# A change to a kernel

A Trainium2 kernel in Tile for eight cores. Each change is traced through the code before it is run; then its result is given, and at the end why.

## The inputs

From the reference program:

~~~python
D_MODEL = 1024
BATCH = 1
SEQ = 1024
DEPTH = 1
N_META = 16
D_CONV = D_MODEL
CONV_WIDTH = 31
N_HEADS = 8
HEAD_DIM = 128
N_KV_HEADS = 2
N_IDX_HEADS = 8
IDX_DIM = 64
TOPK_MAX = 256
D_FF = 2816
FFN_CONV_WIDTH = 3
ROPE_THETA = 10000.0
Q_BLOCK = 128
EPS = 1e-6
META_BONUS = 1e30
COLS = (
    2 * D_CONV,
    N_HEADS * HEAD_DIM,
    N_KV_HEADS * HEAD_DIM,
    N_KV_HEADS * HEAD_DIM,
    N_IDX_HEADS * IDX_DIM,
    IDX_DIM,
    N_IDX_HEADS,
    2 * D_MODEL,
)
D_IN_PROJ = sum(COLS)
kernel_name = "hybrid_conformer_dsa_gated_block"
_drawn_inputs = setup_float32
def setup_float32(seed: int = 0) -> dict:
    key = jax.random.key(0)
    ks = jax.random.split(key, 20)
    f32 = jnp.float32
    def nrm(k, shape, scale):
        return jax.random.normal(k, shape, f32) * scale
    def gain(k, shape):
        return 1.0 + 0.05 * jax.random.normal(k, shape, f32)
    return {
        "x": jax.random.normal(ks[0], (BATCH, SEQ, D_MODEL), f32),
        "meta_tokens": nrm(ks[1], (N_META, D_MODEL), 1.0),
        "mix_norm_g": gain(ks[2], (DEPTH, D_MODEL)),
        "w_in": nrm(ks[3], (DEPTH, D_MODEL, D_IN_PROJ), D_MODEL ** -0.5),
        "conv_ln_g": gain(ks[4], (DEPTH, D_CONV)),
        "conv_ln_b": nrm(ks[5], (DEPTH, D_CONV), 0.01),
        "conv_dw_w": nrm(ks[6], (DEPTH, CONV_WIDTH, D_CONV), CONV_WIDTH ** -0.5),
        "conv_dw_b": nrm(ks[7], (DEPTH, D_CONV), 0.01),
        "conv_pw_out": nrm(ks[8], (DEPTH, D_CONV, D_MODEL), D_CONV ** -0.5),
        "attn_w_o": nrm(ks[9], (DEPTH, N_HEADS * HEAD_DIM, D_MODEL), (N_HEADS * HEAD_DIM) ** -0.5),
        "w_merge_out": nrm(ks[10], (DEPTH, D_MODEL, D_MODEL), D_MODEL ** -0.5),
        "ffn_norm_g": gain(ks[11], (DEPTH, D_MODEL)),
        "ffn_up": nrm(ks[12], (DEPTH, D_MODEL, 2 * D_FF), D_MODEL ** -0.5),
        "ffn_dw_w": nrm(ks[13], (DEPTH, FFN_CONV_WIDTH, 2 * D_FF), FFN_CONV_WIDTH ** -0.5),
        "ffn_dw_b": nrm(ks[14], (DEPTH, 2 * D_FF), 0.01),
        "ffn_down": nrm(ks[15], (DEPTH, D_FF, D_MODEL), D_FF ** -0.5),
        "final_norm_g": gain(ks[16], (D_MODEL,)),
    }
def setup_float32(seed=0):
    import zlib
    import numpy as np
    out = dict(_drawn_inputs(seed))
    spreads = {}
    factors = {'conv_ln_g': 2.789, 'conv_ln_b': 8.0, 'conv_dw_b': 8.0, 'ffn_dw_b': 8.0}
    for name, (base, spread) in spreads.items():
        noise = np.random.default_rng([zlib.crc32(name.encode()), seed]).standard_normal(out[name].shape)
        drawn = base * np.exp(spread * noise) if base else spread * noise
        out[name] = __import__('jax').numpy.asarray(drawn.astype(out[name].dtype))
    for name, factor in factors.items():
        out[name] = (out[name] * factor).astype(out[name].dtype)
    return out
def setup_inputs():
    return {k: jnp.asarray(v).astype(jnp.bfloat16) for k, v in setup_float32(0).items()}
~~~

## The kernel

This version passes the check below. Parts that the changes do not touch are left out, as marked.

~~~python
import numpy as np
import ml_dtypes
from concourse.libnrt import PhysicalAddress, get_dma_mask_from_physical, logical_to_physical_core_id
from concourse import mybir
import concourse.bass as bass
AF = mybir.ActivationFunctionType
ALU = mybir.AluOpType
AX = mybir.AxisListType
F32 = mybir.dt.float32
I32 = mybir.dt.int32
BF = mybir.dt.bfloat16
GROUPS = [list(range(8))]
AXES = ("core_a", "core_b", "hbm")
D = 1024
S = 1024
NM = 16
DFF = 2816
EPS = 1e-6
NEG = -1e30
NB = 9
NW = 6
NE = 8
# ... lines 23 to 25 left out
LAG = 6
GQ = (2, 3, 4, 5)
ON_ACT = (2, 4, 5, 6)
TOPK = 256
def input_shard_spec():
    return {
        "x": (None, AXES, None),
        "conv_dw_w": (None, None, AXES),
        "conv_dw_b": (None, AXES),
    }
def _bf(a):
    return np.ascontiguousarray(np.asarray(a, np.float32).astype(ml_dtypes.bfloat16))
# ... lines 38 to 89 left out
def kernel(tc, ins, outs):
    nc = tc.nc
    T = {k: nc.inline_tensor(v, name="tab_" + k) for k, v in _tables().items()}
    w_in = ins["w_in"][0]
    def kview(w):
        return w.rearrange("(k p) c -> p k c", p=128)
    from contextlib import ExitStack
    with ExitStack() as es:
        P = es.enter_context(tc.sbuf_pool(name="pers", bufs=1))
        W = es.enter_context(tc.sbuf_pool(name="wts", bufs=NW))
        PS = es.enter_context(tc.psum_pool(name="ps", bufs=1))
        es_e = ExitStack()
        E = es_e.enter_context(tc.sbuf_pool(name="early", bufs=1))
        L = es_e.enter_context(tc.sbuf_pool(name="late", bufs=1))
        def b1(dt=F32):
            return PS.tile([128, 512 if dt == F32 else 1024], dt, tag="b1", bufs=4, name="b1")
        def b2():
            return PS.tile([128, 1024], F32, tag="b2", bufs=2, name="b2")
        KEEP = {"mats", "ft", "dwT", "gfb", "ki_all", "kv_all", "hT_all", "ga_rx", "gb_rx", "c_rx", "hb_rx",
                "sTb", "h3", "rs", "sg2", "fo", "fs", "warm", "sel", "hb_tx", "vA", "lnh", "xT", "kTm", "vm"}
        LATE = {"csq", "ls", "zc", "zT", "mb", "qT", "vb", "osb", "oT", "mix", "att", "ssq", "sT", "sg2", "rs", "lmeta",
                "qm", "ml", "m8", "mp", "mpT", "pm", "pmT"}
        def SYNC():
            return mybir.DependencyInfo(mybir.DependencyClass.Sync, mybir.DependencyReason.DATA)
        def follow(later, earlier):
            tc.add_manual_dep(later.ins, earlier.ins.name,
                              mybir.DependencyInfo(mybir.DependencyClass.NoSync, mybir.DependencyReason.DATA),
                              reason="issue order")
        def pt(shape, dt, name):
            return (P if name in KEEP else L if name in LATE else E).tile(shape, dt, name=name)
        mm = nc.tensor.matmul
        V, A, G = nc.vector, nc.scalar, nc.gpsimd
        ET = mybir.EngineType
# ... lines 123 to 127 left out
        def load(dst, src, lag=2, dep=None):
            i = nc.sync.dma_start(out=dst, in_=src)
            if len(big) >= lag:
                tc.add_manual_dep(i.ins, big[-lag].ins.name, SYNC(), reason="pace")
            if dep is not None:
                tc.add_manual_dep(i.ins, dep.ins.name, SYNC(), reason="order")
            big.append(i)
        def wtile(shape, pool=None, tag="w", bufs=None):
            t = (pool or W).tile([128, 4096], BF, tag=tag, name="w", **({"bufs": bufs} if bufs else {}))
            n = int(np.prod(shape[1:]))
            v = t[:, 0:n]
            if len(shape) == 3:
                return v.rearrange("p (a b) -> p a b", a=shape[1])
            return v.rearrange("p (a b c) -> p a b c", a=shape[1], b=shape[2])
# ... lines 142 to 151 left out
        w_qi = E.tile([128, 8, 584], BF, tag="bg", name="w_qi")
        nc.sync.dma_start(out=w_qi[:, :, 512:584], in_=wi[:, :, 4096:4168])
        mats = pt([128, 6, 128], BF, "mats")
        A.dma_start(out=mats[:], in_=T["mats"][:, :, :])
# ... lines 156 to 159 left out
        A.dma_start(out=cs[:, 2:4, 16:144], in_=T["cs"][:, 2:4, bass.ds(pid_a * 128 + 16, 128)])
# ... lines 161 to 169 left out
        dummy = E.tile([128, 512], BF, tag="xs", bufs=2, name="dummy")
# ... lines 171 to 173 left out
        def heat(n, first=False):
            ps = b1()
            d = dummy[:] if first else mats[:, 0:4, :].rearrange("p a b -> p (a b)")
            for _ in range(n):
                mm(ps[:], lhsT=d[:, 0:128], rhs=d, start=True, stop=True)
        def rows(v):
            return v.flatten().rearrange("(r c) -> r c", c=128)
# ... lines 181 to 192 left out
        wk4 = E.tile([128, 512], BF, tag="sg", bufs=2, name="wk4")
        V.memset(wk4[0:36, :], 0.0)
        wk4 = wk4[:].rearrange("v (g p c) -> v g p c", g=4, p=4)
        brow = E.tile([128, 512], BF, tag="sa", bufs=2, name="brow")
# ... lines 197 to 203 left out
        TPC = (0, 1024, 4168, 5192)
        def load_tp(i, dep=None):
            load(w_tp[:, :, i, :], wi[:, :, bass.ds(pid * 128 + TPC[i], 128)], dep=dep)
# ... lines 207 to 220 left out
        def send(i, dst, src, **kw):
            incs[i] = cc.remote_dma_broadcast_einops(dst, src, remote_sem=cc.sems[i], **kw)
        def recv(i, dst):
            cc.wait_inc(cc.sems[i], incs[i], acquire=[dst])
# ... lines 225 to 228 left out
        junk = [E.tile([128, 1072], BF, tag="s2", bufs=4, name="junk")[:, 0:D] for _ in range(2)]
        hh = [E.tile([128, 1072], BF, tag="s2", bufs=4, name="hh")[:, 0:D] for _ in range(2)]
# ... lines 231 to 241 left out
        for half in range(2):
# ... lines 243 to 246 left out
            if half:
                for k in range(4):
                    A.activation(hT[:, 4 + k, 16:144], tp[:, k * 128:k * 128 + 128], AF.Identity,
                                 scale=gmix[:, 4 + k:5 + k])
            else:
                V.tensor_tensor(hT[:, 0:4, 16:144], tp[:, 0:512].rearrange("p (k n) -> p k n", k=4),
                                gmix[:, 0:4].unsqueeze(2).to_broadcast([128, 4, 128]), ALU.mult)
# ... lines 254 to 256 left out
        def rope(ps, reps, fin, split=False):
            m = reps * 128
            xs = E.tile([128, 512], BF, tag="xs", bufs=2, name="xs")
# ... lines 260 to 263 left out
            t1 = E.tile([128, 512], BF, tag="t1", bufs=2, name="t1")
            t2 = E.tile([128, 512], BF, tag="t2", bufs=3, name="t2")
            def v3(a):
                return a[:, 0:m].rearrange("p (r n) -> p r n", r=reps)
# ... lines 268 to 275 left out
        def rope_p(ps, n, w, c0, out):
            m = n * w
            def v3(a):
                return a[:, 0:m].rearrange("p (r n) -> p r n", r=n)
# ... lines 280 to 283 left out
            t2 = E.tile([128, 512], BF, tag="t2", bufs=3, name="t2")
# ... lines 285 to 289 left out
            G.tensor_tensor(v3(t2), v3(t2), sb, ALU.mult)
            G.tensor_tensor(out, out, v3(t2), ALU.add)
            yield
        ki_own = pt([128, 128], BF, "ki_own")
        ps = b1()
# ... lines 295 to 298 left out
        r_ki = rope(ps[:, 0:128], 1,
                    lambda a, b: V.tensor_tensor(ki_own[:].unsqueeze(1), a, b, ALU.add))
        next(r_ki)
        def qfin(t0):
            def f(a, b):
                for i in range(2):
                    V.tensor_tensor(qz[64 * i:64 * i + 64, 2 * t0 + i:2 * t0 + 4:2, :], a[64 * i:64 * i + 64],
                                    b[64 * i:64 * i + 64], ALU.add)
            return f
        r_qi = []
        for t0 in (0, 2):
            ps = b1()
            for t in range(2):
                for k in range(8):
                    if t0 + t == 0 and k == 4:
                        ki_done = next(r_ki)
                    mm(ps[:, t * 128:t * 128 + 128], lhsT=w_qi[:, k, (t0 + t) * 128:(t0 + t) * 128 + 128],
# ... lines 316 to 333 left out
        def wdiag(h):
            V.tensor_scalar(dgw[:, h, :], ident, widx[:, h:h + 1], None, ALU.mult)
        dwT = pt([128, 176], F32, "dwT")
        w4 = pt([128, 4, 36], BF, "w4")
        pz = PS.tile([128, 2048], BF, tag="b2", bufs=2, name="pz")
# ... lines 339 to 350 left out
        Dg = E.tile([128, 8, 584], BF, tag="bg", name="Dg")[:].rearrange("p a b -> p (a b)")[:, 0:4 * 36 * 32]
        Dg = Dg.rearrange("p (g v c) -> p g v c", g=4, v=36)
        def build_D(g):
            G.tensor_tensor(Dg[:, g], w4[:, g, :].unsqueeze(2).to_broadcast([128, 36, 32]),
                            delta.unsqueeze(1).to_broadcast([128, 36, 32]), ALU.mult)
# ... lines 356 to 361 left out
        def load_q(i):
            for k in range(2):
                load(w_q[i][:, 4 * k:4 * k + 4, :], wi[:, 4 * k:4 * k + 4, 2048 + 512 * i:2560 + 512 * i])
# ... lines 365 to 370 left out
        vis = L.tile([128, 1024], BF, tag="pe", bufs=2, name="vis")
# ... lines 372 to 378 left out
        def dots_mm(u):
            p, i = divmod(u, 2)
            for h in (2 * p, 2 * p + 1):
                b = 64 * (h % 2)
                dps[h, i] = b1()
                mm(dps[h, i][:], lhsT=qz[b:b + 64, h, :], rhs=ki_all[b:b + 64, 4 * i:4 * i + 4, :],
                   start=True, stop=True)
        def dots_ev(u):
            p, i = divmod(u, 2)
            for h in (2 * p, 2 * p + 1):
                if i == 0:
                    rr[h] = E.tile([128, 1072], BF, tag="s2", bufs=4, name="relu")[:, 0:1024]
                o = rr[h][:, 512 * i:512 * i + 512]
                if h % 2 == 0 or u % 4 == 3:
                    A.activation(o, dps[h, i][:], AF.Relu)
                else:
                    V.tensor_scalar(o, dps[h, i][:], 0.0, None, ALU.max)
        def wsum(u):
            p, i = divmod(u, 2)
            for h in (2 * p, 2 * p + 1):
                mm(acc[:, 512 * i:512 * i + 512], lhsT=dgw[:, h, :], rhs=rr[h][:, 512 * i:512 * i + 512],
                   start=h == 0, stop=h == 7)
# ... lines 401 to 431 left out
        ps = b1()
# ... lines 433 to 445 left out
        ps = b1()
# ... lines 447 to 472 left out
        ps = b1()
# ... lines 474 to 477 left out
        sz = L.tile([128, 1024], F32, tag="lm", bufs=2, name="sz")
        jk = L.tile([128, 1024], BF, tag="pT", bufs=2, name="jk")
# ... lines 480 to 482 left out
        K = float(TOPK - NM)
        V.tensor_tensor_reduce(sz[:], acc[:], vis[:], 1.0, 0.0, ALU.mult, ALU.add, s1)
        A.activation(jk[:], sz[:], AF.Square, accum_out=s2)
        V.tensor_tensor(sc[:], acc[:], cm[:], ALU.add)
        V.tensor_scalar(mu, s1, inv_n, None, ALU.mult)
        V.tensor_tensor(mu2, mu, mu, ALU.mult)
# ... lines 489 to 492 left out
        wn = pt([128, 20], F32, "wn")
        V.scalar_tensor_tensor(th, kd, sg_, mu, ALU.mult, ALU.add)
        V.tensor_scalar(wn[:], ft[:, 0:20], sg_, ksum, ALU.mult, ALU.mult)
        for n in range(NB):
            V.tensor_scalar(jk[:], sc[:], th, 0.0, ALU.is_ge, ALU.add, accum_out=cnt)
            V.tensor_scalar(dd, cnt, K, wn[:, 10 + n:11 + n], ALU.is_ge, ALU.mult)
            V.scalar_tensor_tensor(th, dd, wn[:, n:n + 1], th, ALU.subtract, ALU.add)
        V.scalar_tensor_tensor(hi, wn[:, NB - 1:NB], 1.001, th, ALU.mult, ALU.add)
        V.tensor_scalar(jk[:], sc[:], hi, 0.0, ALU.is_ge, ALU.add, accum_out=cnt)
        V.scalar_tensor_tensor(sz[:], jk[:], NEG, sc[:], ALU.mult, ALU.add)
        V.tensor_scalar(jj, cnt, -1.0, K - 1, ALU.mult, ALU.add)
        V.tensor_scalar(jj, jj, 0.0, 7.0, ALU.max, ALU.min)
        v8 = pt([128, 8], F32, "v8")
        v8b = pt([128, 8], F32, "v8b")
        V.max(out=v8[:], in_=sz[:])
        V.scalar_tensor_tensor(v8b[:], rowt[:, 8:16], jj, v8[:], ALU.is_equal, ALU.mult, accum_out=th)
        V.tensor_scalar(th, th, -1e28, small, ALU.max, ALU.add)
        mb = pt([128, 1024], BF, "mb")
        V.tensor_scalar(mb[:], sc[:], th, NEG, ALU.is_lt, ALU.mult)
        hc = pt([128, 1040], BF, "hc")
        Xp = E.tile([128, 1072], BF, tag="s2", bufs=4, name="Xp")[:].rearrange("p (g t) -> p g t", g=4)
        G.memset(Xp[:, :, 0:8], 0.0)
        def tp_mm(i, blk):
            ps = b1()
            if blk < 2:
                for k in range(8):
                    mm(ps[:], lhsT=w_tp[:, k, i, :], rhs=hT_all[:, 4 * blk:4 * blk + 4, k, :], start=k == 0, stop=k == 7)
                return ps
            for k in range(8):
                mm(ps[:, 0:16], lhsT=w_tp[:, k, i, :], rhs=hT[:, k, 0:16], start=k == 0, stop=k == 7)
            return ps
        for blk in (2, 0, 1):
            n = 512 if blk < 2 else 16
            c0 = 16 + 512 * blk if blk < 2 else 0
            pg = tp_mm(1, blk)
            sg = E.tile([128, 512], BF, tag="sg", bufs=2, name="sg")
# ... lines 529 to 533 left out
            sa = E.tile([128, 512], BF, tag="sa", bufs=2, name="sa")
# ... lines 535 to 542 left out
        def shift_in(g, p, eng):
            (A.copy if eng is A else eng.tensor_copy)(
                Xp[32 * p:32 * p + 32, g, 8:268],
                hc[32 * g:32 * g + 32, :].rearrange("c (t p) -> c p t", p=4)[:, p, :])
        for g in range(4):
            for p in range(4):
                shift_in(g, p, G if p < 2 else A)
        def load2(w):
            r = []
            for i in range(2):
                t = wtile([128, 8, 512])
                for k in range(2):
                    load(t[:, 4 * k:4 * k + 4, :], kview(w)[:, 4 * k:4 * k + 4, 512 * i:512 * i + 512])
                r.append(t)
            return r
# ... lines 558 to 567 left out
        def special():
# ... lines 569 to 580 left out
            V.tensor_tensor(ml[:], ps[0:8, 0:32].rearrange("p (g m) -> p g m", g=2),
                            ft[0:8, 32:64].rearrange("p (g m) -> p g m", g=2), ALU.add)
            m8 = pt([8, 4], F32, "m8")
            V.tensor_reduce(m8[:, 0:2], ml[:], AX.X, ALU.max)
            V.tensor_tensor(ml[:], ml[:], m8[:, 0:2].unsqueeze(2).to_broadcast([8, 2, 16]), ALU.subtract)
            A.activation(ml[:], ml[:], AF.Exp, scale=c_s)
            yield
            V.tensor_reduce(m8[:, 2:4], ml[:], AX.X, ALU.add)
            V.reciprocal(m8[:, 2:4], m8[:, 2:4])
            mp = pt([8, 2, 16], BF, "mp")
# ... lines 591 to 604 left out
        csq = L.tile([128, 8, 130], BF, tag="sq", name="csq")
        ls = pt([128, 4, 130], F32, "ls")
        lb = pt([128, 2, 130], BF, "lb")
        zc = L.tile([128, 8, 130], BF, tag="zo", name="zc")
        zT = pt([128, 8, 130], BF, "zT")
        def ln_sq():
            return G.tensor_tensor(csq[:, 0:4, :], c_rx[:, 0:4, :], c_rx[:, 0:4, :], ALU.mult)
        def ln_stats():
            st = b1()
            for k in range(8):
                mm(st[:, 0:130], lhsT=ones, rhs=c_rx[:, k, :], start=k == 0, stop=k == 7)
            for k in range(8):
                mm(st[:, 256:386], lhsT=ones, rhs=csq[:, k, :], start=k == 0, stop=k == 7)
            A.activation(ls[:, 0, :], st[:, 0:130], AF.Copy, scale=1.0 / D)
            A.activation(ls[:, 2, :], st[:, 256:386], AF.Copy, scale=1.0 / D)
        def ln_var():
            V.tensor_tensor(ls[:, 1, :], ls[:, 0, :], ls[:, 0, :], ALU.mult)
            V.tensor_tensor(ls[:, 1, :], ls[:, 2, :], ls[:, 1, :], ALU.subtract)
            V.tensor_scalar(ls[:, 1, :], ls[:, 1, :], 0.0, EPS, ALU.max, ALU.add)
        def ln_rs():
            v, y, t = ls[:, 1, :], ls[:, 3, :], ls[:, 2, :]
            V.tensor_scalar(y.bitcast(I32), v.bitcast(I32), 1, None, ALU.arith_shift_right)
            V.tensor_scalar(y.bitcast(I32), y.bitcast(I32), -1.0, 1597463007.0, ALU.mult, ALU.add)
            for _ in range(2):
                G.tensor_tensor(t, y, y, ALU.mult)
                G.tensor_tensor(t, t, v, ALU.mult)
                G.tensor_scalar(t, t, -0.5, 1.5, ALU.mult, ALU.add)
                i = G.tensor_tensor(y, y, t, ALU.mult)
            return i
        def ln_sub():
            G.tensor_tensor(zc[:], c_rx[:], ls[:, 0, :].unsqueeze(1).to_broadcast([128, 8, 130]), ALU.subtract)
        def ln_apply():
            ln_half(G, 1)
        def ln_half(eng, i):
            eng.tensor_tensor(zc[:, 4 * i:4 * i + 4, :], zc[:, 4 * i:4 * i + 4, :],
                              ls[:, 3, :].unsqueeze(1).to_broadcast([128, 4, 130]), ALU.mult)
        def ln_affine(k0, k1):
            for k in range(k0, k1):
                V.tensor_scalar(zc[:, k, :], zc[:, k, :], lnh[:, k:k + 1], lnh[:, 8 + k:9 + k], ALU.mult, ALU.add)
        def ln_tanh(i):
            A.activation(zT[:, 4 * i:4 * i + 4, :], zc[:, 4 * i:4 * i + 4, :], AF.Tanh)
        def ln_sum(i):
            V.scalar_tensor_tensor(zT[:, 4 * i:4 * i + 4, :], zT[:, 4 * i:4 * i + 4, :], 1.0,
                                   zc[:, 4 * i:4 * i + 4, :], ALU.add, ALU.mult)
        c_tx = pt([128, 8, 130], BF, "c_tx")
        def window(src, c0, w):
            v = src[:, c0:c0 + 1]
            return bass.AP(tensor=v.tensor, offset=v.offset, ap=[list(v.ap[0]), [32, 8], [1, w]])
        def shift_out(g, r, src, eng):
            q = 3 - r
            n = 33 if q >= 2 else 32
            c0 = 3 if q >= 2 else 4
            d0 = q - 2 if q >= 2 else q + 2
            (A.copy if eng is A else eng.tensor_copy)(
                c_tx[32 * g:32 * g + 32, :, d0:d0 + 4 * n - 3:4], window(src[32 * r:32 * r + 32, :], c0, n))
        g_tx = [pt([128, 8, 130], BF, "g_tx%d" % i) for i in range(2)]
        def gate(i, blk):
            pg = tp_mm(2 + i, blk)
            if blk < 2:
                A.activation(g_tx[i][:, 4 * blk:4 * blk + 4, 2:130],
                             pg[:].rearrange("p (r n) -> p r n", r=4), AF.Tanh, scale=0.5)
            else:
                A.activation(g_tx[i][:, :, 0:2], pg[:, 14:16].unsqueeze(1).to_broadcast([128, 8, 2]), AF.Tanh,
                             scale=0.5)
        def gate_q(q):
            ps = b1()
            for k in range(8):
                mm(ps[:, 0:256], lhsT=w_tp[:, k, 3, :], rhs=hT_all[:, 2 * q:2 * q + 2, k, :], start=k == 0, stop=k == 7)
            A.activation(g_tx[1][:, 2 * q:2 * q + 2, 2:130], ps[:, 0:256].rearrange("p (r n) -> p r n", r=2),
                         AF.Tanh, scale=0.5)
# ... lines 675 to 677 left out
        def conv(g):
# ... lines 679 to 684 left out
            if g != 1:
                for r in range(4):
                    shift_out(g, r, ps, V if g == 2 else A)
            else:
                cev = E.tile([128, 512], BF, tag="t1", bufs=2, name="cev")
# ... lines 690 to 692 left out
        def proj_T(w, rhs, fn, groups=((0, 3), (3, 3), (6, 2))):
            for (n0, n) in groups:
                ps = b1()
                for k in range(8):
                    for i in range(n):
                        c = n0 + i
                        mm(ps[:, 130 * i:130 * i + 130], lhsT=w[c // 4][:, k, (c % 4) * 128:(c % 4) * 128 + 128],
                           rhs=rhs[:, k, :], start=k == 0 and i == 0, stop=k == 7, skip_group_check=True)
                fn(n0, n, ps[:, 0:130 * n].rearrange("p (r n) -> p r n", r=n))
                yield
        mix = pt([128, 8, 130], BF, "mix")
        osb = L.tile([128, 8, 130], BF, tag="sq", name="osb")
        O = {}
        lps, pes, pTs, lms = {}, {}, {}, {}
        def logits(h):
            lp = lps[h] = b2()
            for i in range(2):
                mm(lp[:, 512 * i:512 * i + 512], lhsT=qT[:, h, 2:130],
                   rhs=kv_all[:, 4 * i:4 * i + 4, 128 * (h // 4):128 * (h // 4) + 128], start=True, stop=True)
        def ttr(h):
            lm = lms[h] = L.tile([128, 1024], F32, tag="lm", bufs=2, name="lm")
            V.tensor_tensor_reduce(lm[:], lps[h][:], mb[:], -c_s, mmax[:, h:h + 1], ALU.add, ALU.min, mxx[:, h:h + 1])
        def expo(h):
            pe = pes[h] = L.tile([128, 1024], BF, tag="pe", bufs=2, name="pe")
            A.activation(pe[:], lms[h][:], AF.Exp, bias=mxx[:, h:h + 1], scale=-1.0, accum_out=ssum[:, h:h + 1])
        def flip(h):
            tp = b1(BF)
            for k in range(8):
                nc.tensor.transpose(tp[:, 128 * k:128 * k + 128], pes[h][:, 128 * k:128 * k + 128], ident)
            pTs[h] = L.tile([128, 1024], BF, tag="pT", bufs=2, name="pT")
            (A.copy if h in ON_ACT else V.tensor_copy)(pTs[h][:], tp[:])
        def av(h):
            g = h // 4
            if g not in O:
                O[g] = b1()
            for k in range(8):
                mm(O[g][:, 128 * (h % 4):128 * (h % 4) + 128], lhsT=pTs[h][:, 128 * k:128 * k + 128],
                   rhs=kv_all[:, k, 256 + 128 * g:384 + 128 * g],
                   start=(k == 0 and h % 4 == 0), stop=False, skip_group_check=True)
        pm = pt([128, 8, 16], BF, "pm")
        pmT = pt([64, 2, 128], BF, "pmT")
        def fin_a(g):
            h0, h1 = 4 * g, 4 * g + 4
            V.tensor_tensor(lmeta[:, h0:h1, :], lmeta[:, h0:h1, :],
                            mxx[:, h0:h1].unsqueeze(2).to_broadcast([128, 4, 16]), ALU.subtract)
            A.activation(pm[:, h0:h1, :], lmeta[:, h0:h1, :], AF.Exp, scale=-1.0)
        def fin_a2(g):
            h0, h1 = 4 * g, 4 * g + 4
            V.tensor_reduce(msum[:, h0:h1], pm[:, h0:h1, :], AX.X, ALU.add)
            V.tensor_tensor(msum[:, h0:h1], msum[:, h0:h1], ssum[:, h0:h1], ALU.add)
            V.reciprocal(rinv[:, h0:h1], msum[:, h0:h1])
        def fin_b(g):
            tp = b1(BF)
            nc.tensor.transpose(tp[0:64, 0:128], pm[:, 4 * g:4 * g + 4, :].rearrange("p h m -> p (h m)"), ident)
            V.tensor_copy(pmT[:, g, :], tp[0:64, 0:128])
        def fin_c(g):
            mm(O[g][:], lhsT=pmT[:, g, :], rhs=vb[:, 4 * g:4 * g + 4, :], start=False, stop=True, skip_group_check=True)
            V.tensor_tensor(osb[:, 4 * g:4 * g + 4, 0:128], O[g][:].rearrange("p (h d) -> p h d", h=4),
                            rinv[:, 4 * g:4 * g + 4].unsqueeze(2).to_broadcast([128, 4, 128]), ALU.mult)
        def fin_d(g):
            tp = b1(BF)
            for h in range(4):
                nc.tensor.transpose(tp[:, 128 * h:128 * h + 128], osb[:, 4 * g + h, 0:128], ident)
            V.tensor_copy(oT[:, 4 * g:4 * g + 4, 2:130], tp[:, 0:512].rearrange("p (h n) -> p h n", h=4))
        es_m.close()
        es_m.enter_context(tc.manual_schedule(engines={ET.PE, ET.SP, ET.Pool, ET.Activation, ET.DVE}))
        recv(1, kv_all[:])
        next(spc)
        conv(0)
        logits(0)
        ttr(0)
        expo(0)
        logits(1)
        ttr(1)
        next(spc)
        conv(1)
        expo(1)
        conv(2)
        logits(2)
        next(spc)
        conv(3)
        ttr(2)
        for g in range(2):
            G.tensor_tensor(vb[:, 4 * g:4 * g + 4, :],
                            vx[:, 128 * g:128 * g + 128].unsqueeze(1).to_broadcast([64, 4, 128]),
                            ft[0:64, 20:24].unsqueeze(2).to_broadcast([64, 4, 128]), ALU.mult)
        send(4, c_rx[:], c_tx[:], rearrange="R p S c -> S p R c")
        recv(3, ga_rx[:])
        recv(4, c_rx[:])
        pwg = proj_T(w_pw, zT, lambda n0, n, ps: V.scalar_tensor_tensor(
            mix[:, n0:n0 + n, :], ga_rx[:, n0:n0 + n, :], 1.0, ps, ALU.add, ALU.mult))
        for h in range(8):
            if 0 < h < 6:
                logits(h + 2)
                ttr(h + 2)
            flip(h)
            if h < 6:
                expo(h + 2)
            if h == 0:
                gate(1, 2)
                ln_done = ln_sq()
            if h in GQ:
                gate_q(h - GQ[0])
            if h == GQ[3]:
                send(8, gb_rx[:], g_tx[1][:], rearrange="R p S c -> S p R c")
            if h == 2:
                V.tensor_tensor(csq[:, 4:8, :], c_rx[:, 4:8, :], c_rx[:, 4:8, :], ALU.mult)
                ln_stats()
                ln_sub()
            if h == 3:
                ln_var()
                ln_rs()
                ln_apply()
            if h:
                av(h - 1)
            if 3 <= h <= 4:
                next(spc)
            if h == 3:
                fin_a(0)
            if h == 4:
                fin_a2(0)
                fin_b(0)
            if h == 5:
                ln_half(V, 0)
                ln_affine(0, 4)
                fin_c(0)
            if h == 6:
                ln_tanh(0)
                fin_a(1)
                ln_affine(4, 8)
            if h == 7:
                ln_tanh(1)
                ln_sum(0)
                ln_sum(1)
                fin_d(0)
        av(7)
        next(pwg)
        recv(8, gb_rx[:])
        fin_a2(1)
        rwarm = A.activation(warm[:, 0:1], rinv[:, 7:8], AF.Abs_reciprocal_sqrt)
        fin_b(1)
        next(pwg)
        fin_c(1)
        next(pwg)
        fin_d(1)
        def mixb(n0, n, ps):
            t = L.tile([128, 3, 130], BF, tag="mb3", bufs=2, name="mb3")
            V.scalar_tensor_tensor(t[:, 0:n, :], gb_rx[:, n0:n0 + n, :], 1.0, ps, ALU.add, ALU.mult)
            V.tensor_tensor(mix[:, n0:n0 + n, :], mix[:, n0:n0 + n, :], t[:, 0:n, :], ALU.add)
        for _ in proj_T(w_o, oT, mixb):
            pass
        sT = pt([128, 8, 130], F32, "sT")
        sTb = pt([128, 8, 130], BF, "sTb")
        ssq = L.tile([128, 8, 130], BF, tag="sq", name="ssq")
        rs = pt([128, 2, 130], F32, "rs")
        pid_g = nc.gpsimd.partition_id()
        sg2 = pt([128, 8, 130], BF, "sg2")
        hb_tx = pt([128, 16], BF, "hb_tx")
        hb_ev = []
        def resid(n0, n, ps):
            V.scalar_tensor_tensor(sT[:, n0:n0 + n, :], ps, 0.5, xT[:, n0:n0 + n, :], ALU.mult, ALU.add)
            if n0 + n == 8:
                for dst, c0 in ((hb_tx[:], 128), (hb_rx[:, 0, :], 0)):
                    hb_ev.append(V.tensor_copy(dst.rearrange("p (k c) -> p k c", k=8), sT[:, :, c0:c0 + 2]))
                send(5, hb_rx[:, 1:9, :], hb_tx[:], repeat="R p e -> S p R e")
            A.activation(ssq[:, n0:n0 + n, :], sT[:, n0:n0 + n, :], AF.Square)
            G.tensor_copy(sTb[:, n0:n0 + n, :], sT[:, n0:n0 + n, :])
            V.tensor_tensor(sg2[:, n0:n0 + n, :], sT[:, n0:n0 + n, :],
                            gffn[:, n0:n0 + n].unsqueeze(2).to_broadcast([128, n, 130]), ALU.mult)
        for _ in proj_T(w_mg, mix, resid, ((0, 3), (3, 3), (6, 1), (7, 1))):
            pass
        st = b1()
        for k in range(8):
            mm(st[:, 0:130], lhsT=ones, rhs=ssq[:, k, :], start=k == 0, stop=k == 7)
        A.activation(rs[:, 1, :], st[:, 0:130], AF.Abs_reciprocal_sqrt, scale=1.0 / D, bias=ft[:, 28:29])
        h3 = pt([128, 8, 130], BF, "h3")
        hb_done = hb_ev[0]
        for i in range(2):
            V.tensor_tensor(h3[:, 4 * i:4 * i + 4, 2:130], sg2[:, 4 * i:4 * i + 4, 2:130],
                            rs[:, 1, 2:130].unsqueeze(1).to_broadcast([128, 4, 128]), ALU.mult)
        V.tensor_copy(rs[:, 0, 2:130], rs[:, 1, 2:130])
        recv(5, hb_rx[:])
        es_e.close()
        FP = es.enter_context(tc.sbuf_pool(name="ffn", bufs=1, reuse_waits="tile"))
        K2 = FP
        up = kview(ins["ffn_up"][0])
        dn = ins["ffn_down"][0].rearrange("(t p) c -> p t c", p=128)
        wu, wd = {}, {}
        def fslot(shape, i):
            if i < NE or i >= NE + NW:
                return wtile(shape, FP, "f%d" % i, 1)
            return wtile(shape)
        slot = 0
        for c in range(11):
            wu[c] = fslot([128, 8, 2, 256], slot)
            slot += 1
            for i in range(2):
                load(wu[c][:, :, i, :], up[:, :, i * DFF + 256 * c:i * DFF + 256 * c + 256],
                     lag=3 if slot > NE + 1 else 2, dep=ln_done if c == 0 else hb_done if (slot, i) == (NE + 1, 0) else None)
            if c % 2 == 0:
                n = min(2, 11 - c)
                w = fslot([128, 2 * n, D], slot)
                slot += 1
                for q in range(n):
                    load(w[:, 2 * q:2 * q + 2, :], dn[:, 2 * (c + q):2 * (c + q) + 2, :], lag=3 if slot > NE + 1 else 2)
                for q in range(n):
                    wd[c + q] = w[:, 2 * q:2 * q + 2, :]
        es_m.close()
        es.enter_context(tc.manual_schedule(engines={ET.PE, ET.SP, ET.Pool, ET.Activation, ET.DVE}))
        F = [b2() for _ in range(2)]
        def fmm(k):
            mm(F[k // 4][:, 128 * (k % 4):128 * (k % 4) + 128], lhsT=sTb[:, k, 2:130], rhs=ident, start=k % 4 == 0,
               stop=False, skip_group_check=True)
        for k in range(6):
            fmm(k)
        dwv = dwT[:].rearrange("p (j t) -> p j t", j=4)
        ups, ys, gg = {}, {}, {}
        def up_mm(u, c0, c1, src, half=(0, 1)):
            c, j = divmod(u, 2)
            if u not in ups:
                ups[u] = b1()
            for i in half:
                for k in range(8):
                    mm(ups[u][:, 130 * i + c0:130 * i + c1], lhsT=wu[c][:, k, i, 128 * j:128 * j + 128],
                       rhs=src[:, k, c0:c1], start=k == 0, stop=k == 7)
        def evac(u):
            ps = ups[u]
            y = ys[u] = [K2.tile([128, 128], F32, tag="y%d" % i, bufs=4, name="y%d" % i) for i in range(2)]
            for i in range(2):
                t = 22 * i + u
                b = 130 * i
                A.activation(y[i][:], ps[:, b + 2:b + 130], AF.Identity, scale=dwv[:, 2, t:t + 1],
                             bias=dwv[:, 3, t:t + 1])
            for o in (1, 0):
                for i in range(2):
                    t = 22 * i + u
                    b = 130 * i + o
                    V.scalar_tensor_tensor(y[i][:], ps[:, b:b + 128], dwv[:, o, t:t + 1], y[i][:], ALU.mult, ALU.add)
        def glu(u, eng):
            y = ys[u]
            A.activation(y[0][:], y[0][:], AF.Silu)
            gg[u] = K2.tile([128, 128], BF, tag="gg", bufs=7, name="gg")
            eng.tensor_tensor(gg[u][:], y[0][:], y[1][:], ALU.mult)
        def down(u, half=(0, 1)):
            c, j = divmod(u, 2)
            for i in half:
                mm(F[i][:, 0:512], lhsT=gg[u][:], rhs=wd[c][:, j, 512 * i:512 * i + 512],
                   start=False, stop=u == 21, skip_group_check=True)
        up_mm(0, 2, 130, sg2)
        fmm(6)
        fmm(7)
        hs = K2.tile([128, 8, 2], BF, tag="hs", name="hs")
        hq = K2.tile([128, 8, 2], BF, tag="hq", name="hq")
        G.tensor_copy(hs[:], hb_rx[:, bass.ds(pid_g, 1), :].rearrange("p o (k c) -> p (o k) c", k=8))
        A.activation(hq[:], hs[:], AF.Square)
        G.tensor_tensor(sg2[:, :, 0:2], hs[:], gffn.unsqueeze(2).to_broadcast([128, 8, 2]), ALU.mult)
        up_mm(1, 2, 130, sg2, (0,))
        hst = b1()
        for k in range(8):
            mm(hst[:, 0:2], lhsT=ones, rhs=hq[:, k, :], start=k == 0, stop=k == 7)
        A.activation(rs[:, 0, 0:2], hst[:, 0:2], AF.Abs_reciprocal_sqrt, scale=1.0 / D, bias=ft[:, 28:29])
        G.tensor_tensor(h3[:, :, 0:2], sg2[:, :, 0:2], rs[:, 0, 0:2].unsqueeze(1).to_broadcast([128, 8, 2]), ALU.mult)
        A.activation(warm[:, 1:2], rs[:, 0, 0:1], AF.Silu)
        up_mm(1, 0, 130, sg2, (1,))
        up_mm(1, 0, 2, sg2, (0,))
        up_mm(0, 0, 2, sg2)
        for u in range(2):
            raw = K2.tile([128, 2, 130], F32, tag="raw", bufs=2, name="raw")
            V.tensor_tensor(raw[:], ups[u][:, 0:260].rearrange("p (i n) -> p i n", i=2),
                            rs[:, 0, :].unsqueeze(1).to_broadcast([128, 2, 130]), ALU.mult)
            ups[u] = raw[:].rearrange("p i n -> p (i n)")
        for u in range(22):
            if u >= 2:
                up_mm(u, 0, 130, h3)
            evac(u)
            if u >= 1:
                glu(u - 1, G)
            if u >= LAG:
                down(u - LAG)
        glu(21, V)
        fs = pt([128, 4], F32, "fs")
        A.activation(warm[:, 0:1], ft[:, 28:29], AF.Abs_reciprocal_sqrt)
        for u in range(22 - LAG, 21):
            down(u, (0,))
        for u in range(22 - LAG, 20):
            down(u, (1,))
        down(21, (0,))
        down(20, (1,))
        down(21, (1,))
        junk = K2.tile([128, 512], BF, tag="junk", name="junk")
        A.activation(junk[:], F[0][:, 0:512], AF.Square, accum_out=fs[:, 0:1])
        fg = K2.tile([128, 512], BF, tag="fg", name="fg")
        V.tensor_scalar(fs[:, 2:3], fs[:, 0:1], 1.0 / D, ft[:, 28:29], ALU.mult, ALU.add)
        V.tensor_tensor(fg[:], F[0][:, 0:512], gfb[:, 0:512], ALU.mult)
        A.activation(junk[:], F[1][:, 0:512], AF.Square, accum_out=fs[:, 1:2])
        A.activation(fs[:, 3:4], fs[:, 1:2], AF.Abs_reciprocal_sqrt, scale=1.0 / D, bias=fs[:, 2:3])
        fo = pt([128, D], BF, "fo")
        ov = outs[0][0].rearrange("(r p) c -> p r c", p=128)
        cols = [(256 * i, 256 * i + 256) for i in range(4)]
        fsem = [cc.sems[i] for i in (6, 7, 9, 10)]
        for c0, c1 in cols:
            if c0 < 512:
                V.tensor_scalar(fo[:, c0:c1], fg[:, c0:c1], fs[:, 3:4], None, ALU.mult)
            else:
                V.scalar_tensor_tensor(fo[:, c0:c1], F[c0 // 512][:, c0 % 512:c0 % 512 + c1 - c0], fs[:, 3:4], gfb[:, c0:c1], ALU.mult, ALU.mult)
            (nc.sync, nc.scalar)[c0 // 256 % 2].dma_start(out=ov[:, 0, c0:c1], in_=fo[:, c0:c1])
        for arm in tc.SwitchCoreId([ET.Pool]):
            rank = arm.logical % 8
            chip = arm.logical - rank
            node = arm.node_id_4
            def phys(k):
                return logical_to_physical_core_id(chip + k, node)
            dst = PhysicalAddress.from_phys(phys(0), node_id=node)
            for i, (c0, c1) in enumerate(cols if rank else []):
                cc.remote_dma(fa[:, rank, c0:c1], fo[:, c0:c1], remote_sem=fsem[i], pid=dst.pnc,
                              routing_id=dst.rid,
                              dma_engine_mask=get_dma_mask_from_physical(phys(rank), phys(0)))
            if rank == 0:
                got = sum(get_dma_mask_from_physical(phys(k), phys(0)).bit_count() for k in range(1, 8))
                for i, (c0, c1) in enumerate(cols):
                    cc.wait_inc(fsem[i], got, acquire=[fa[:, 1:8, c0:c1]])
        for i, (c0, c1) in enumerate(cols):
            (nc.sync, nc.scalar)[i % 2].dma_start(out=ov[:, 1:8, c0:c1], in_=fa[:, 1:8, c0:c1])
~~~

## The check

Each version is built for the chip and then run in the instruction-level simulator with its race detector on. The run must end, and the outputs must be finite and agree with the reference within bounds. A version can fail by a data race, a semaphore race, a deadlock, NaN or inf, wrong values, a read of memory that it has not written, or a refusal by the build. The simulator fills memory that was never written with NaN and refuses most reads of bytes that still belong to an earlier tile. Tile gives a tile its slot at its first write; tiles of one tag take their slots in the order in which the code first writes them, while other ready work may be reordered; a deadlock over slots is found when the kernel is built.

## Change 1, to the kernel above

~~~diff
--- before.py
+++ after.py
@@ -927,7 +927,7 @@
                 for i in range(2):
                     t = 22 * i + u
                     b = 130 * i + o
-                    V.scalar_tensor_tensor(y[i][:], ps[:, b:b + 128], dwv[:, o, t:t + 1], y[i][:], ALU.mult, ALU.add)
+                    (G if u < 2 and i == 0 else V).scalar_tensor_tensor(y[i][:], ps[:, b:b + 128], dwv[:, o, t:t + 1], y[i][:], ALU.mult, ALU.add)
         def glu(u, eng):
             y = ys[u]
             A.activation(y[0][:], y[0][:], AF.Silu)
~~~

### Trace

1. The diff has one hunk, in `evac(u)`. The call `V.scalar_tensor_tensor(y[i][:], ps[:, b:b + 128], dwv[:, o, t:t + 1], y[i][:], ALU.mult, ALU.add)` goes to `G` when `u < 2 and i == 0`, and stays on `V` otherwise. Operands touched: `y[0]` (tags `y0`, four slots, F32), `ps = ups[u]`, and `dwv`, a view of `dwT`. No semaphore, pool tag, shape or index is altered.

2. Which calls move? `evac` runs for u = 0..21.
 - u = 0: o = 1 then 0, i = 0 gives two calls on G, with t = 0 and b = 1, 0.
 - u = 1: again two calls on G, with t = 1.
 - u = 2, u = 10, u = 21: all four calls stay on V.
 So four instructions move in total.

3. Does G read PSUM? `up_mm` sets `ups[u] = b1()`, which is a PSUM tile, and the Trainium skill's PSUM page says that GpSimd cannot touch PSUM. For u = 0 and 1, however, the code before the loop runs `raw = K2.tile([128, 2, 130], F32, tag="raw", bufs=2, name="raw")`, writes it from the PSUM tile on V, and then sets `ups[u] = raw[:].rearrange("p i n -> p (i n)")`. `K2 = FP`, and `FP` is `tc.sbuf_pool(name="ffn", ...)`. The rebinding is in `for u in range(2)`, ahead of `for u in range(22)`. At `evac(0)` and `evac(1)`, `ps` is therefore an SBUF view of 260 F32 columns. The boundary `u < 2` matches the rebinding exactly; u = 2 takes PSUM through `up_mm(2, 0, 130, h3)` and stays on V.

4. Are the indices in bounds? With i = 0, b is 1 and then 0, so the columns are 1:129 and 0:128 of 260. Both lie inside the first 130 columns of `raw`, all of which V wrote. `dwv[:, o, t:t + 1]` is `dwT`, `pt([128, 176], F32, "dwT")`, viewed with j = 4 and t = 44; o is 0 or 1. It is in SBUF, in pool `P`, since "dwT" is in KEEP. The F32 scalar and F32 tensors agree in dtype.

5. Is the instruction form legal on G? The printed code gives G `tensor_tensor`, `tensor_scalar` with immediates (`G.tensor_scalar(t, t, -0.5, 1.5, ...)`), `memset` and `tensor_copy`. No printed line gives G a `scalar_tensor_tensor` or a pointer scalar. The skill's GPSIMD page describes an elementwise C++ loop with two read FIFOs, and lists no refusal for this form; whether this opcode has a Pool version, the Trainium skill does not say. The call has two tensor inputs and one [128, 1] scalar, the same start partition for all operands, and F32 throughout. Nothing printed supports a refusal, but this remains the open point.

6. Is the order of data kept? For u = 0 the chain on `y[0]` is: the ACT Identity write, G with o = 1, G with o = 0, ACT Silu in `glu(0, G)`, then `G.tensor_tensor(gg[u][:], y[0][:], y[1][:], ALU.mult)`. Every operand is a pool tile, so RAW and WAW dependencies are tracked per tile and waits are generated. The engines are under `tc.manual_schedule`, which fixes issue order; the `tile_critical` exemption does not appear here. The G-to-G pair reads and writes the same 128 partitions, so each Q7 core meets only its own 16 partitions.

7. Can the fixed order form a cycle? G's trace order is evac(0): two calls; evac(1): two calls; then glu(0)'s product, and onward. `evac(1)` on G needs `raw` for u = 1 and ACT's y[0] for u = 1. ACT's order is Identity pairs for u = 0, Identity pairs for u = 1, then Silu for u = 0. Silu(0) waits on G's evac(0) calls, which precede everything later on G. The product of glu(0) waits on Silu(0) and on V's y[1] chain. V's evac(1) calls on y[1] wait only on ACT and `raw`. No later instruction is needed by an earlier one.

8. Do slots change? `y0` has four buffers, and the fifth tile (u = 4) is first written by ACT after `glu(2)` in code order. That write waits for the readers of u = 0, whose last one is G's product. `raw` has two tiles in two slots, so nothing reuses them.

9. Do the values hold? The expression is `(ps * dw) + y`, with the same order of o for i = 0 and F32 data. Only rounding detail could differ, well under a bf16 bound.

10. The riskiest new access is G's read of `ps`, closed by `ups[u] = raw[:].rearrange("p i n -> p (i n)")`. The remaining doubt is whether the build admits `scalar_tensor_tensor` on this engine, which no printed line shows. The forecast is a pass, with a build refusal as the alternative.

Verdict before the run: it passes the check (chance of passing: 77 in 100).

### Result

The version was refused by the build.

~~~text
ValueError: I-1698: Engine Pool is invalid for TensorScalarPtr instruction. Must be DVE. A scalar_tensor_tensor runs only on the Vector engine (DVE), and the compiler refuses the program. Use nc.vector.scalar_tensor_tensor
~~~

## Trying a fix

Message I-1698 says that Pool cannot run `TensorScalarPtr`, the instruction built from `scalar_tensor_tensor`, and that it must be DVE. The changed line in `evac` sends that call to `G` for `u < 2 and i == 0`, so four calls are illegal: two values of u times two of o. Step 5 left this form open; the operands are not at fault, since `ps` is the SBUF `raw` there. No other printed line gives `G` this call. A repair that keeps the move has to give these four taps on Pool a legal form. `G.tensor_tensor` with a broadcast operand is already used in `build_D`, so a product and then an add give the same tap. The product needs a scratch tile, because both taps read overlapping columns of `raw`. The `junk` slot holds 1024 bytes per partition, and the scratch needs 512.

~~~diff
--- before.py
+++ after.py
@@ -928,5 +928,10 @@
                     t = 22 * i + u
                     b = 130 * i + o
-                    (G if u < 2 and i == 0 else V).scalar_tensor_tensor(y[i][:], ps[:, b:b + 128], dwv[:, o, t:t + 1], y[i][:], ALU.mult, ALU.add)
+                    if u < 2 and i == 0:
+                        tap = K2.tile([128, 128], F32, tag="junk", name="tap")
+                        G.tensor_tensor(tap[:], ps[:, b:b + 128], dwv[:, o, t:t + 1].to_broadcast([128, 128]), ALU.mult)
+                        G.tensor_tensor(y[i][:], y[i][:], tap[:], ALU.add)
+                    else:
+                        V.scalar_tensor_tensor(y[i][:], ps[:, b:b + 128], dwv[:, o, t:t + 1], y[i][:], ALU.mult, ALU.add)
         def glu(u, eng):
             y = ys[u]
~~~

Pool now receives only `tensor_tensor` on SBUF F32 operands, a form the kernel already builds. Four `tap` tiles take turns in the one `junk` slot, each read by the add before the next product, and the final `junk` comes much later, so no cycle over slots arises and no space is added. The remaining risks are the two-dimensional broadcast and a second refusal that the first one hid. Both look small, and the values differ only by rounding at most. Chance of passing: 90 in 100.

The patched version passed the check.

The run confirms that Pool can carry these four taps as `G.tensor_tensor` pairs with a broadcast scalar, though the patched version was not run on a chip. The patch cures the fault and keeps the move. Eight Pool instructions replace four, and the taps share one scratch slot. The forecast's "Pool now receives only `tensor_tensor`" holds for the taps alone: `G.tensor_copy(hs[:], ...)` also runs on Pool.

## Why change 1 failed

An opcode has to be accepted on the engine that is asked to run it, whatever memory its operands lie in. The build's message supplies this rule for `scalar_tensor_tensor`, which belongs to the Vector engine. Before the change, all calls of this form in `evac` stood on `V`, and that kept them legal.

On a chip. The build refuses this version, so no program exists and nothing reaches a chip.

The trace in hindsight. Step 5 asked the deciding question, noted that "No printed line gives G a `scalar_tensor_tensor` or a pointer scalar", and then moved on. It took the lack of a printed refusal as support for legality. Step 10 repeated this and forecast a pass with the doubt still open.

The printed code carried a warning: each `scalar_tensor_tensor` in it is called on `V`, among them those in `resid`, `mixb` and `ln_sum`, while `G` is given `tensor_tensor`, `tensor_scalar` with immediates, `tensor_copy` and `memset`. That pattern raises the suspicion but proves nothing; the rule itself has to be known.

Step 3's finding that `ps` is in SBUF for u = 0 and 1 holds, and the patched version relies on it when Pool reads `ps`. Step 7's order of the calls on `G` and ACT agrees with the printed loop. Steps 6 to 9 deal with ordering, slots and values, on which the refusal did not turn.

To carry over. When a change moves an instruction to another engine, check that this opcode is accepted there before checking memories and ordering; `scalar_tensor_tensor` is accepted only on the Vector engine, even with all operands in SBUF.
